# Reordered and paced start-up loads of the mixing stage (constants, input columns, first weight slabs, biases), with the input transposes and splits moved to match

A Trainium2 kernel in raw Bass, reviewed for correctness before it was run.

## The reference

~~~python
import jax, jax.numpy as jnp
from jax import lax
import numpy as np
D_MODEL = 2048
BATCH = 1
SEQ = 256
DEPTH = 1
GRID_W = 64
MIX_WIDTH = D_MODEL
CONV_WIDTH = MIX_WIDTH // 2
NA_HEADS = 16
NA_HEAD_DIM = (MIX_WIDTH - CONV_WIDTH) // NA_HEADS
NA_WIDTH = NA_HEADS * NA_HEAD_DIM
CONV_KERNEL = 31
WIN_ROWS_MAX = 8
WIN_COLS = 16
D_FF = 4 * D_MODEL
IN_COLS = 2 * CONV_WIDTH + 3 * NA_WIDTH
RMS_EPS = 1e-6
LN_EPS = 1e-5
NEG_INF = -1e30
def rms_norm(x, g):
    xf = x.astype(jnp.float32)
    y = xf * lax.rsqrt(jnp.mean(xf * xf, axis=-1, keepdims=True) + RMS_EPS)
    return (y * g.astype(jnp.float32)).astype(x.dtype)
def layer_norm(x, g, b):
    xf = x.astype(jnp.float32)
    mu = jnp.mean(xf, axis=-1, keepdims=True)
    xc = xf - mu
    var = jnp.mean(xc * xc, axis=-1, keepdims=True)
    y = xc * lax.rsqrt(var + LN_EPS) * g.astype(jnp.float32) + b.astype(jnp.float32)
    return y.astype(x.dtype)
def conformer_conv_group(a, gate, w_dw, b_dw, ln_g, ln_b):
    u = a * jax.nn.sigmoid(gate)
    u = lax.conv_general_dilated(
        u, w_dw[:, None, :].astype(u.dtype),
        window_strides=(1,),
        padding=[(CONV_KERNEL // 2, CONV_KERNEL // 2)],
        dimension_numbers=("NWC", "WIO", "NWC"),
        feature_group_count=CONV_WIDTH,
    ) + b_dw.astype(u.dtype)
    return jax.nn.silu(layer_norm(u, ln_g, ln_b))
def neighbourhood_attention_group(q, k, v, rpb):
    B, T, _ = q.shape
    rows = T // GRID_W
    kr = min(WIN_ROWS_MAX, rows)
    r = np.arange(rows)
    c = np.arange(GRID_W)
    row_start = np.clip(r - kr // 2, 0, rows - kr)
    row_idx = row_start[:, None] + np.arange(kr)[None, :]
    col_start = np.clip(c - WIN_COLS // 2, 0, GRID_W - WIN_COLS)
    col_mask = (c[None, :] >= col_start[:, None]) & (c[None, :] < col_start[:, None] + WIN_COLS)
    dr = row_idx - r[:, None] + (WIN_ROWS_MAX - 1)
    dc = np.clip(c[None, :] - c[:, None], -(WIN_COLS - 1), WIN_COLS - 1) + (WIN_COLS - 1)
    bias = rpb[:, dr[:, None, :, None], dc[None, :, None, :]].astype(jnp.float32)
    def to_grid(t):
        return t.reshape(B, rows, GRID_W, NA_HEADS, NA_HEAD_DIM)
    qg, kg, vg = to_grid(q), to_grid(k), to_grid(v)
    k_rows = kg[:, row_idx]
    v_rows = vg[:, row_idx]
    s = jnp.einsum("brwhd,brkvhd->bhrwkv", qg, k_rows,
                   preferred_element_type=jnp.float32) * (NA_HEAD_DIM ** -0.5)
    s = jnp.where(col_mask[:, None, :], s + bias, NEG_INF)
    p = jax.nn.softmax(s.reshape(B, NA_HEADS, rows, GRID_W, kr * GRID_W), axis=-1)
    p = p.reshape(s.shape).astype(v.dtype)
    o = jnp.einsum("bhrwkv,brkvhd->brwhd", p, v_rows)
    return o.reshape(B, T, NA_WIDTH)
def first_inputs(seed: int = 0) -> dict:
    key = jax.random.key(seed)
    ks = jax.random.split(key, 16)
    f32 = jnp.float32
    x = jax.random.normal(ks[0], (BATCH, SEQ, D_MODEL), f32)
    w_in = jax.random.normal(ks[1], (DEPTH, D_MODEL, IN_COLS), f32) * D_MODEL ** -0.5
    w_dw = jax.random.normal(ks[2], (DEPTH, CONV_KERNEL, CONV_WIDTH), f32) * CONV_KERNEL ** -0.5
    b_dw = jax.random.normal(ks[3], (DEPTH, CONV_WIDTH), f32) * 0.01
    conv_ln_g = 1.0 + 0.05 * jax.random.normal(ks[4], (DEPTH, CONV_WIDTH), f32)
    conv_ln_b = 0.01 * jax.random.normal(ks[5], (DEPTH, CONV_WIDTH), f32)
    rpb = 0.02 * jax.random.normal(ks[6], (DEPTH, NA_HEADS, 2 * WIN_ROWS_MAX - 1, 2 * WIN_COLS - 1), f32)
    w_out = jax.random.normal(ks[7], (DEPTH, MIX_WIDTH, D_MODEL), f32) * MIX_WIDTH ** -0.5
    w_up = jax.random.normal(ks[8], (DEPTH, D_MODEL, D_FF), f32) * D_MODEL ** -0.5
    w_down = jax.random.normal(ks[9], (DEPTH, D_FF, D_MODEL), f32) * D_FF ** -0.5
    pre_mix_g = 1.0 + 0.05 * jax.random.normal(ks[10], (DEPTH, D_MODEL), f32)
    post_mix_g = 1.0 + 0.05 * jax.random.normal(ks[11], (DEPTH, D_MODEL), f32)
    pre_mlp_g = 1.0 + 0.05 * jax.random.normal(ks[12], (DEPTH, D_MODEL), f32)
    post_mlp_g = 1.0 + 0.05 * jax.random.normal(ks[13], (DEPTH, D_MODEL), f32)
    return {"x": x, "w_in": w_in, "w_dw": w_dw, "b_dw": b_dw, "conv_ln_g": conv_ln_g,
            "conv_ln_b": conv_ln_b, "rpb": rpb, "w_out": w_out, "w_up": w_up, "w_down": w_down,
            "pre_mix_g": pre_mix_g, "post_mix_g": post_mix_g, "pre_mlp_g": pre_mlp_g,
            "post_mlp_g": post_mlp_g}
def first_block(x, w_in, w_dw, b_dw, conv_ln_g, conv_ln_b, rpb, w_out, w_up, w_down,
              pre_mix_g, post_mix_g, pre_mlp_g, post_mlp_g):
    splits = [CONV_WIDTH, 2 * CONV_WIDTH, 2 * CONV_WIDTH + NA_WIDTH, 2 * CONV_WIDTH + 2 * NA_WIDTH]
    for l in range(DEPTH):
        h = rms_norm(x, pre_mix_g[l])
        proj = h @ w_in[l]
        a, gate, q, k, v = jnp.split(proj, splits, axis=-1)
        yc = conformer_conv_group(a, gate, w_dw[l], b_dw[l], conv_ln_g[l], conv_ln_b[l])
        ya = neighbourhood_attention_group(q, k, v, rpb[l])
        mix = jnp.concatenate([yc, ya], axis=-1) @ w_out[l]
        x = x + rms_norm(mix, post_mix_g[l])
        h = rms_norm(x, pre_mlp_g[l])
        f = jnp.square(jax.nn.relu(h @ w_up[l])) @ w_down[l]
        x = x + rms_norm(f, post_mlp_g[l])
    return x
MLA_HEADS = 16
Q_LORA = 512
KV_LORA = 512
QK_NOPE = 128
QK_ROPE = 64
V_HEAD = 128
QK_HEAD = QK_NOPE + QK_ROPE
ROPE_THETA = 10000.0
Q_BLOCK = 128
SGU_WIDTH = D_MODEL
SGU_GROUPS = 8
SGU_GROUP_DIM = SGU_WIDTH // SGU_GROUPS
CHUNK = 128
PEER_HEADS = 8
N_KEYS = 128
N_EXPERTS = N_KEYS * N_KEYS
PEER_TOPK = 16
KEY_DIM = 128
TOKEN_BLOCK = 128
EPS = 1e-6
OFF_CQ = Q_LORA
OFF_CKV = OFF_CQ + KV_LORA
OFF_KPE = OFF_CKV + QK_ROPE
OFF_SGU = OFF_KPE + 2 * SGU_WIDTH
IN_COLS_2 = OFF_SGU + 2 * D_MODEL
def rmsnorm(x, g):
    xf = x.astype(jnp.float32)
    r = lax.rsqrt(jnp.mean(xf * xf, axis=-1, keepdims=True) + EPS)
    return (xf * r).astype(x.dtype) * g
def layernorm(x, g, b):
    xf = x.astype(jnp.float32)
    mu = jnp.mean(xf, axis=-1, keepdims=True)
    var = jnp.mean(jnp.square(xf - mu), axis=-1, keepdims=True)
    return ((xf - mu) * lax.rsqrt(var + EPS)).astype(x.dtype) * g + b
def rope(x, positions):
    d = x.shape[-1]
    freqs = ROPE_THETA ** (-jnp.arange(0, d, 2, dtype=jnp.float32) / d)
    ang = positions.astype(jnp.float32)[..., None] * freqs
    cos = jnp.cos(ang)[:, :, None, :].astype(x.dtype)
    sin = jnp.sin(ang)[:, :, None, :].astype(x.dtype)
    x1, x2 = x[..., : d // 2], x[..., d // 2 :]
    return jnp.concatenate([x1 * cos - x2 * sin, x1 * sin + x2 * cos], axis=-1)
def causal_block_attention(q, k, v):
    B, S, H, Dq = q.shape
    Dv = v.shape[-1]
    nb = S // Q_BLOCK
    qb = q.reshape(B, nb, Q_BLOCK, H, Dq).transpose(1, 0, 2, 3, 4)
    key_pos = jnp.arange(S)
    scale = Dq ** -0.5
    def one_block(args):
        q_blk, blk = args
        s = jnp.einsum("bqhd,bkhd->bhqk", q_blk, k).astype(jnp.float32) * scale
        q_pos = blk * Q_BLOCK + jnp.arange(Q_BLOCK)
        mask = q_pos[:, None] >= key_pos[None, :]
        s = jnp.where(mask[None, None], s, -jnp.inf)
        p = jax.nn.softmax(s, axis=-1).astype(v.dtype)
        return jnp.einsum("bhqk,bkhd->bqhd", p, v)
    o = lax.map(one_block, (qb, jnp.arange(nb)))
    return o.transpose(1, 0, 2, 3, 4).reshape(B, S, H * Dv)
def mla_branch(c_q, c_kv, k_pe, positions, g_q_a, w_uq, g_kv_a, w_ukv):
    B, S, _ = c_q.shape
    q = jnp.einsum("bsr,rhd->bshd", rmsnorm(c_q, g_q_a), w_uq)
    q = jnp.concatenate([q[..., :QK_NOPE], rope(q[..., QK_NOPE:], positions)], axis=-1)
    kv = jnp.einsum("bsr,rhd->bshd", rmsnorm(c_kv, g_kv_a), w_ukv)
    k_nope, v = kv[..., :QK_NOPE], kv[..., QK_NOPE:]
    k_pe = rope(k_pe[:, :, None, :], positions)
    k = jnp.concatenate([k_nope, jnp.broadcast_to(k_pe, (B, S, MLA_HEADS, QK_ROPE))], axis=-1)
    return causal_block_attention(q, k, v)
def sgu_branch(z, ln_g, ln_b, w_spatial, b_spatial):
    z = jax.nn.gelu(z)
    u, v = z[..., :SGU_WIDTH], z[..., SGU_WIDTH:]
    v = layernorm(v, ln_g, ln_b)
    B, S, _ = v.shape
    vg = v.reshape(B, S // CHUNK, CHUNK, SGU_GROUPS, SGU_GROUP_DIM)
    w = w_spatial * jnp.tril(jnp.ones((CHUNK, CHUNK), dtype=w_spatial.dtype))[None]
    mixed = jnp.einsum("gts,bcsgd->bctgd", w, vg) + b_spatial.T[None, None, :, :, None]
    return u * mixed.reshape(B, S, SGU_WIDTH)
def peer_ffn(h, w_pq, peer_keys, peer_u, peer_v):
    B, S, D = h.shape
    q = jnp.einsum("bsd,dhk->bshk", h, w_pq).reshape(B, S, PEER_HEADS, 2, KEY_DIM)
    sub = jnp.einsum("bshpk,hpnk->bshpn", q, peer_keys).astype(jnp.float32)
    s, i = lax.top_k(sub, PEER_TOPK)
    cand = (s[..., 0, :, None] + s[..., 1, None, :]).reshape(B, S, PEER_HEADS, PEER_TOPK * PEER_TOPK)
    cidx = (i[..., 0, :, None] * N_KEYS + i[..., 1, None, :]).reshape(B, S, PEER_HEADS, PEER_TOPK * PEER_TOPK)
    top_s, pos = lax.top_k(cand, PEER_TOPK)
    idx = jnp.take_along_axis(cidx, pos, axis=-1)
    gate = jax.nn.softmax(top_s, axis=-1).astype(h.dtype)
    nt = (B * S) // TOKEN_BLOCK
    hb = h.reshape(nt, TOKEN_BLOCK, D)
    ib = idx.reshape(nt, TOKEN_BLOCK, PEER_HEADS, PEER_TOPK)
    gb = gate.reshape(nt, TOKEN_BLOCK, PEER_HEADS, PEER_TOPK)
    def one_block(args):
        x_blk, i_blk, g_blk = args
        u = jnp.take(peer_u, i_blk, axis=0)
        a = jax.nn.gelu(jnp.einsum("td,thkd->thk", x_blk, u)) * g_blk
        v = jnp.take(peer_v, i_blk, axis=0)
        return jnp.einsum("thk,thkd->td", a, v)
    return lax.map(one_block, (hb, ib, gb)).reshape(B, S, D)
def second_inputs(seed: int = 0) -> dict:
    key = jax.random.key(seed)
    ks = jax.random.split(key, 24)
    f32 = jnp.float32
    nrm = lambda k, shape, scale: jax.random.normal(k, shape, f32) * scale
    gain = lambda k, shape: 1.0 + 0.05 * jax.random.normal(k, shape, f32)
    L = DEPTH
    x = jax.random.normal(ks[0], (BATCH, SEQ, D_MODEL), f32)
    offsets = jax.random.randint(ks[1], (BATCH, 1), 0, 4096, dtype=jnp.int32)
    positions = offsets + jnp.arange(SEQ, dtype=jnp.int32)[None, :]
    return {
        "x": x,
        "positions": positions,
        "g_norm1": gain(ks[2], (L, D_MODEL)),
        "w_in": nrm(ks[3], (L, D_MODEL, IN_COLS_2), D_MODEL ** -0.5),
        "g_q_a": gain(ks[4], (L, Q_LORA)),
        "w_uq": nrm(ks[5], (L, Q_LORA, MLA_HEADS, QK_HEAD), Q_LORA ** -0.5),
        "g_kv_a": gain(ks[6], (L, KV_LORA)),
        "w_ukv": nrm(ks[7], (L, KV_LORA, MLA_HEADS, QK_NOPE + V_HEAD), KV_LORA ** -0.5),
        "sgu_ln_g": gain(ks[8], (L, SGU_WIDTH)),
        "sgu_ln_b": nrm(ks[9], (L, SGU_WIDTH), 0.02),
        "w_spatial": nrm(ks[10], (L, SGU_GROUPS, CHUNK, CHUNK), CHUNK ** -0.5),
        "b_spatial": gain(ks[11], (L, SGU_GROUPS, CHUNK)),
        "b_gate": nrm(ks[12], (L, 2 * D_MODEL), 0.01),
        "w_out": nrm(ks[13], (L, D_MODEL, D_MODEL), D_MODEL ** -0.5),
        "g_norm2": gain(ks[14], (L, D_MODEL)),
        "w_peer_q": nrm(ks[15], (L, D_MODEL, PEER_HEADS, 2 * KEY_DIM), D_MODEL ** -0.5),
        "peer_keys": nrm(ks[16], (L, PEER_HEADS, 2, N_KEYS, KEY_DIM), KEY_DIM ** -0.5),
        "peer_u": nrm(ks[17], (L, N_EXPERTS, D_MODEL), D_MODEL ** -0.5),
        "peer_v": nrm(ks[18], (L, N_EXPERTS, D_MODEL), PEER_HEADS ** -0.5),
        "g_final": gain(ks[19], (D_MODEL,)),
    }
def second_block(x, positions, g_norm1, w_in, g_q_a, w_uq, g_kv_a, w_ukv, sgu_ln_g, sgu_ln_b,
              w_spatial, b_spatial, b_gate, w_out, g_norm2, w_peer_q, peer_keys, peer_u,
              peer_v, g_final):
    for l in range(DEPTH):
        h = rmsnorm(x, g_norm1[l])
        proj = h @ w_in[l]
        c_q = proj[..., :OFF_CQ]
        c_kv = proj[..., OFF_CQ:OFF_CKV]
        k_pe = proj[..., OFF_CKV:OFF_KPE]
        z_sgu = proj[..., OFF_KPE:OFF_SGU]
        gates = jax.nn.sigmoid(proj[..., OFF_SGU:] + b_gate[l])
        o_a = mla_branch(c_q, c_kv, k_pe, positions, g_q_a[l], w_uq[l], g_kv_a[l], w_ukv[l])
        o_b = sgu_branch(z_sgu, sgu_ln_g[l], sgu_ln_b[l], w_spatial[l], b_spatial[l])
        merged = gates[..., :D_MODEL] * o_a + gates[..., D_MODEL:] * o_b
        x = x + merged @ w_out[l]
        h2 = rmsnorm(x, g_norm2[l])
        x = x + peer_ffn(h2, w_peer_q[l], peer_keys[l], peer_u[l], peer_v[l])
    return rmsnorm(x, g_final)
def setup_inputs(seed=0):
    out = dict(first_inputs(seed))
    for name, value in second_inputs(seed + 1).items():
        if name != "x":
            out[name + "_2"] = value
    return out
def reference(
    x, w_in, w_dw, b_dw, conv_ln_g, conv_ln_b, rpb, w_out, w_up, w_down, pre_mix_g, post_mix_g,
    pre_mlp_g, post_mlp_g, positions_2, g_norm1_2, w_in_2, g_q_a_2, w_uq_2, g_kv_a_2, w_ukv_2,
    sgu_ln_g_2, sgu_ln_b_2, w_spatial_2, b_spatial_2, b_gate_2, w_out_2, g_norm2_2, w_peer_q_2,
    peer_keys_2, peer_u_2, peer_v_2, g_final_2,
):
    x = first_block(
        x, w_in, w_dw, b_dw, conv_ln_g, conv_ln_b, rpb, w_out, w_up, w_down, pre_mix_g,
        post_mix_g, pre_mlp_g, post_mlp_g,
    )
    return second_block(
        x, positions_2, g_norm1_2, w_in_2, g_q_a_2, w_uq_2, g_kv_a_2, w_ukv_2, sgu_ln_g_2,
        sgu_ln_b_2, w_spatial_2, b_spatial_2, b_gate_2, w_out_2, g_norm2_2, w_peer_q_2,
        peer_keys_2, peer_u_2, peer_v_2, g_final_2,
    )
_drawn_inputs = setup_inputs
def setup_inputs(seed=0):
    import zlib
    import numpy as np
    out = dict(_drawn_inputs(seed))
    spreads = {}
    factors = {'b_dw': 3.148,
     'conv_ln_b': 4.581,
     'rpb': 6.706,
     'g_norm1_2': 2.685,
     'g_q_a_2': 8.0,
     'g_kv_a_2': 5.564,
     'sgu_ln_g_2': 5.312,
     'sgu_ln_b_2': 26.381,
     'b_spatial_2': 3.853,
     'b_gate_2': 22.818,
     'g_norm2_2': 8.0}
    for name, (base, spread) in spreads.items():
        noise = np.random.default_rng([zlib.crc32(name.encode()), seed]).standard_normal(out[name].shape)
        drawn = base * np.exp(spread * noise) if base else spread * noise
        out[name] = __import__('jax').numpy.asarray(drawn.astype(out[name].dtype))
    for name, factor in factors.items():
        out[name] = (out[name] * factor).astype(out[name].dtype)
    return out
~~~

## The kernel before

This version passed the check below.

Parts that the change does not touch are left out, as marked.

~~~python
from contextlib import ExitStack
import concourse.bass as bass
import numpy as np
from concourse import mybir
F32 = mybir.dt.float32
F32R = mybir.dt.float32r
I32 = mybir.dt.int32
U32 = mybir.dt.uint32
U8 = mybir.dt.uint8
ACT = mybir.ActivationFunctionType
ALU = mybir.AluOpType
AX = mybir.AxisListType
P = 128
T = 256
NH = T // P
D = 2048
DC = D // P
CW = D // 2
CC = CW // P
TAPS = 31
PADT = T + TAPS - 1
HEADS, HD = 16, 64
GRID_W, WR, WC = 64, 8, 16
ROWS = T // GRID_W
FF = 4 * D
QUARTERS = FF // D
LORA, NOPE, ROPE, VH = 512, 128, 64, 128
QK = NOPE + ROPE
LC = LORA // P
GROUPS, GD = 8, 256
PH, NKEYS, TOPK = 8, 128, 16
PICKS = PH * TOPK
RING = 4
KPE_W = 256
U_FIRST = KPE_W - ROPE
U_TILE = (D - U_FIRST) // 4
GR = 8
NEG = -1e30
C_ID, C_NA, C_CAUSAL, C_TRIL, C_FREQ, C_IOTA = 0, 128, 384, 512, 640, 672
C_KEPT = 688
C_ALL = 800
VECS = [("pre_mix_g", DC), ("pre_mlp_g", DC), ("g_norm1_2", DC), ("g_norm2_2", DC), ("conv_ln_g", CC),
        ("conv_ln_b", CC), ("b_dw", CC), ("g_q_a_2", LC), ("g_kv_a_2", LC), ("b_spatial_2", GROUPS)]
VEC_AT = {}
# ... lines 45 to 48 left out
VEC_ROWS = _at
def shape_constants():
    c = np.zeros((P, C_ALL), np.float32)
    i, j = np.arange(P)[:, None], np.arange(P)[None, :]
# ... lines 53 to 75 left out
class Core:
    def __init__(self, nc, ctx):
# ... lines 78 to 82 left out
        def sem(name):
            return ctx.enter_context(nc.semaphore(name))
# ... lines 85 to 95 left out
        self.ps = ctx.enter_context(nc.psum_tensor("ps", [P, 8, 512], F32))
# ... lines 97 to 115 left out
    def new(self, *names):
        self.stage += 1
        sems = [self.nc.alloc_semaphore(f"{n}_{self.stage}") for n in names]
# ... lines 119 to 130 left out
    def reuse(self, block, old):
        for s in old:
            self.nc.release_semaphore(s)
# ... lines 134 to 145 left out
    def load_slab(self, sp, dma, tile, i, first=False):
# ... lines 147 to 149 left out
        if isinstance(src, tuple):
            for n in range(2):
                sp.dma_start(self.ring[:, i, :, n * T:(n + 1) * T], src[n]).then_inc(self.landed[i], 16)
            return
        sp.dma_start(self.ring[:, i, :, 0:src.shape[-1]], src).then_inc(self.landed[i], 16)
    def split_high(self, act, tile, i, w=512):
        act.wait_ge(self.landed[i], tile * 16 + (self.paired * 16 + 16))
        act.wait_ge(self.slabs_used, tile * RING + (i + 1))
        for two in (slice(0, 2), slice(2, 4)):
            self.nc.scalar.copy(self.wh[:, i % 2, two, 0:w], self.ring[:, i, two, 0:w]).then_inc(self.high_ready, 1)
    def split_high_part(self, act, tile, i, part):
        if part == 0:
            act.wait_ge(self.landed[i], tile * 16 + (self.paired * 16 + 16))
            act.wait_ge(self.slabs_used, tile * RING + (i + 1))
        two = slice(2 * part, 2 * part + 2)
# ... lines 165 to 340 left out
def residual_tile_stage(core, block, branch, eps, gain_name, junk, nexts=None, evacuate=None, next_w=512):
# ... lines 342 to 360 left out
    def _(pe):
# ... lines 362 to 368 left out
        def turn_first(half):
            pe.wait_ge(x_ready, half + 1)
            for c in range(4):
                nc.tensor.transpose(bank(c)[:, half * P:(half + 1) * P], x[:, half, c * P:(c + 1) * P],
                                    core.ident).then_inc(x_turned, 1)
        def row_block(i, k, halves=range(NH)):
            pe.wait_ge(x_low, 4 * i + k + 5 if i else 4 * halves[0] + k + 1)
# ... lines 376 to 504 left out
def mlp_stage(core, block, w_up, w_down, gain_row, gains, total, gained, nexts, scratch, junk, old):
# ... lines 506 to 509 left out
    NT = D // 512
# ... lines 511 to 515 left out
    with ExitStack() as local:
        core.local = local
        cleared, squared, turned, f_high, f_low, gains_in, added, summed, scaled = core.new(
            "cleared", "squared", "turned", "f_high", "f_low", "gain_rows_in", "quarters_added", "squares_summed",
            "branch_scaled")
        first_half_done, last_read, last_squared = core.new("first_half_done", "last_tile_read", "last_tile_squared")
        fh, fl, relu, square = core.scratch(scratch, ("fh", [P, DC, T], F32R), ("fl", [P, DC, T], F32R),
                                            ("relu", [P, 2, NH, 512]), ("square", [P, 2, NH, 512]))
# ... lines 524 to 539 left out
        def _(pe):
            def turn(q, n):
                pe.wait_ge(squared, q * (2 * NT) + 2 * n + 2)
                pe.wait_ge(f_low, q * (2 * NT) + 2 * n + 2)
                for half in range(NH):
                    for j in range(4):
                        last = nc.tensor.transpose(core.ps[:, 4 + half, j * P:(j + 1) * P],
                                                   square[:, n % 2, half, j * P:(j + 1) * P], core.ident)
                    last.then_inc(turned, 1)
            def quarter(q, first, last=False):
# ... lines 550 to 567 left out
        def _(act):
# ... lines 569 to 600 left out
            quarter(LAST, 0, True)
            nc.scalar.activation(core.small[:, 60:61], core.ident[:, 0:1], ACT.Sqrt)
            core.split_high(act, base + QUARTERS * 2 * NT, 0)
        @block.gpsimd
# ... lines 605 to 686 left out
def load_biases(sp, rpb, bias, biases_in, n):
    row, k = n // ROWS, n % ROWS
    half, r = row // (P // GRID_W), row % (P // GRID_W)
    src = bass.AP(rpb.tensor, (WR - 1 + k - row) * (2 * WC - 1) + WC - GRID_W,
# ... lines 691 to 693 left out
IN_TILES, MIX_TILES, PAIR_TILES = 10, 14, 8
EVEN_BY_ACT = 10
IN_SLABS, MIX_SLABS = IN_TILES * RING, MIX_TILES * RING
TAPS_FROM, TAPS_EACH = 8, 10
def mixing_slab(s):
    if s < IN_SLABS:
        return s // RING, s % RING
    j = s - IN_SLABS
    if j < 8:
        return IN_TILES + j // 2 % 2, 2 * (j // 4) + j % 2
    return IN_TILES + j // RING, j % RING
def last_mixing_slab(t):
    return max(s for s in range(MIX_SLABS) if mixing_slab(s)[0] == t)
def mixing_source(w_in, w_out, s):
    t, r = mixing_slab(s)
    if t < PAIR_TILES:
        at = (0 if t < 4 else 2 * CW) + t % 4 * T
        return tile_view(w_in, at, T)(r), tile_view(w_in, at + CW, T)(r)
    if t < IN_TILES:
        return tile_view(w_in, 4 * CW + (t - 8) * 512)(r)
    return tile_view(w_out, (t - IN_TILES) * 512)(r)
def mixing_stage(core, block, ins, nexts, b):
    nc, base, outs, x = core.nc, core.tiles, core.outs, core.x
    w_in, w_out, rpb, gain_row = (ins[n][0] for n in ("w_in", "w_out", "rpb", "post_mix_g"))
    core.ahead = 1
    const_in, gain_rows_in, rows_in, taps_in, rows_turned, rows_copied, taps_turned, taps_copied = core.new(
        "const_in", "first_rows_in", "rows_in", "taps_in", "rows_turned", "rows_copied", "taps_turned", "taps_copied")
    table_in, = core.new("table_in")
    x_in = core.new(*[f"x_in_{q}" for q in range(4)])
    x_turned, x_high, x_low, x_sums, mean_ready, x_rooted, factored = core.new(
        "x_turned", "x_high", "x_low", "x_sums", "mean_ready", "x_rooted", "factor_steps")
    ms, tmp, x_parts = core.small[:, 0:2], core.small[:, 4:6], core.small[:, 24:32]
    scale, side = HD ** -0.5, (TAPS - 1) // 2
    (upper_biases_in, lower_biases_in, windows_made, gates_ready, pads, ones_in, gated_turned, gated_laid, taps) = core.new(
        "upper_biases_in", "lower_biases_in", "windows_made", "gates_ready", "pads", "ones_in", "gated_turned", "gated_laid",
        "taps_done")
    (mean, centred, squared, var, var_in, rooted, normed, sig, affine, silu, c_high, c_low, stat_steps) = core.new(
        "mean", "centred", "squared", "var", "var_in", "rooted", "normed", "sigmoid", "affine", "silu_ready", "conv_high",
        "conv_low", "stat_steps")
    (qk_turned, qk_laid, scored, masked, exps, inverted, evened, evened_act, probs_turned, probs_laid, mixed, a_high, a_low) = core.new(
        "qk_turned", "qk_laid", "scored", "masks_and_peaks", "exps_ready", "inverted", "probs_even", "probs_even_by_act", "probs_turned",
        "probs_laid", "mixed", "attended_high", "attended_low")
    gains_in, summed, scaled = core.new("gain_rows_in", "squares_summed", "branch_scaled")
    first_half_done, last_squared = core.new("first_half_done", "last_tile_squared")
    first_taps, = core.new("first_taps")
    biases_in = (upper_biases_in, lower_biases_in)
    parts = core.small[:, 16:24]
    work = [(c, k) for c0 in range(0, CC, 2) for k in range(1, TAPS) for c in (c0, c0 + 1)]
    taps_slabs = -(-len(work) // TAPS_EACH)
    laid_at = [TAPS_FROM + (2 * (TAPS - 1) * (p + 1) - 1) // TAPS_EACH for p in range(CC // 2)]
    MEAN, VAR, ROOT = b.stat[:, 0, :], b.stat[:, 1, :], b.stat[:, 2, :]
    MIX_BANKS = (5, 4, 6, 7)
# ... lines 746 to 748 left out
        return core.slabs_used, base * RING + last_mixing_slab(t) + 3
    def bank(t, half):
        return core.ps[:, 2 * (t % 2) + half, :]
    def chunks(z, g):
        return z[:, 4 * g:4 * g + 4, :]
    def mix_bank(g):
        return core.ps[:, MIX_BANKS[g], :].rearrange("p (c t) -> p c t", c=2)
    def cols(t):
        return slice((t - IN_TILES) * 512, (t - IN_TILES + 1) * 512)
    def x_bank(c):
        return core.ps[:, 4 + c % 4, 0:T]
    def x_gain(c):
        return core.v("pre_mix_g", c)
    def head_biases(h, half):
        m = b.bias[:, h, half]
        return bass.AP(m.tensor, m.offset + GRID_W - 1, [list(m.ap[0]), [GRID_W, ROWS], [-1, GRID_W]])
    @block.sync
    def _(sp):
        def some_biases(n0, n):
            for k in range(n0, n0 + n):
                load_biases(sp, rpb, b.bias, biases_in, k)
        sp.dma_start(core.const[:], ins["shape_constants"][:, 0:C_KEPT]).then_inc(const_in, 16)
        x_rows = ins["x"][0].rearrange("(h p) d -> p h d", p=P)
        for s in range(RING):
            columns = slice(s * 512, (s + 1) * 512)
            sp.dma_start(x[:, :, columns], x_rows[:, :, columns]).then_inc(x_in[s], 16)
            core.load_slab(sp, lambda i: mixing_source(w_in, w_out, s), 0, s, first=True)
        some_biases(0, ROWS)
        for s in range(RING, MIX_SLABS):
            core.load_slab(sp, lambda i: mixing_source(w_in, w_out, s), base + s // RING, s % RING)
            if s < 2 * RING:
                some_biases(ROWS + 2 * (s - RING), 2)
            elif s < 3 * RING:
                some_biases(2 * ROWS + s - RING, 1)
            if s == IN_SLABS + RING:
                sp.wait_ge(silu, 2)
                sp.dma_start(b.gains[:], gain_row.partition_broadcast(P)).then_inc(gains_in, 16)
        for i in range(RING):
            core.load_slab(sp, nexts, base + MIX_TILES, i)
    @block.gpsimd
    def _(pool):
        nc.gpsimd.memset(b.ut[:, :, 0:side], 0.0).then_inc(pads, 1)
        nc.gpsimd.memset(b.ut[:, :, side + T:], 0.0).then_inc(pads, 1)
        nc.gpsimd.memset(b.ones[:], 1.0 / CW).then_inc(ones_in, 1)
        pool.wait_ge(const_in, 16)
        pool.wait_ge(pads, 2)
        pool.wait_ge(ones_in, 1)
        step = Steps(pool, windows_made)
        for odd in range(2):
            o = slice((1 - odd) * HD, (2 - odd) * HD)
            mine = core.const[o, C_ID + (1 - odd) * GRID_W:C_ID + (2 - odd) * GRID_W]
            reach = core.const[o, C_NA:C_NA + T]
            reach = bass.AP(reach.tensor, reach.offset + GRID_W - 1, [list(reach.ap[0]), [GRID_W, ROWS], [-1, GRID_W]])
            for n in range(2):
                z = b.qk[o, n, odd]
                step(nc.gpsimd.tensor_copy(z[:, 0].rearrange("p (r k) -> p r k", k=GRID_W),
                                           mine.unsqueeze(1).broadcast_to([HD, ROWS, GRID_W])))
                step(nc.gpsimd.tensor_copy(z[:, 1].rearrange("p (r k) -> p r k", k=GRID_W), reach))
        pool.wait_ge(mixed, len(MIX_BANKS))
    @block.tensor
    def _(pe):
        mm, turn = nc.tensor.matmul, nc.tensor.transpose
        def turn_x(q):
            pe.wait_ge(x_in[q], 16)
            for c in range(4 * q, 4 * q + 4):
                if c >= 4:
                    pe.wait_ge(x_low, c - 3)
                for half in range(NH):
                    last = turn(x_bank(c)[:, half * P:(half + 1) * P], x[:, half, c * P:(c + 1) * P], core.ident)
                last.then_inc(x_turned, 1)
        def turn_taps():
            pe.wait_ge(rows_in, 16 * (len(VECS) - 1))
            turn(core.ps[:, 3, 0:VEC_ROWS], b.vec_rows[:], core.ident[0:VEC_ROWS, 0:VEC_ROWS]).then_inc(rows_turned, 1)
            pe.wait_ge(taps_in, 16)
            for c in range(CC):
                last = turn(core.ps[:, 2, c * 32:c * 32 + TAPS], b.taps_rows[:, c * P:(c + 1) * P], core.ident[0:TAPS, 0:TAPS])
            last.then_inc(taps_turned, 1)
        def first_slab(i):
            for k in range(4):
                pe.wait_ge(x_low, 4 * i + k + 1)
                if k % 2 == 0:
                    pe.wait_ge(core.low_ready, 2 * i + k // 2 + 1)
                for half in range(NH):
                    hi, lo = (z[:, 4 * i + k, half * P:(half + 1) * P] for z in (core.th, core.tl))
                    wh, wl = core.wh[:, i % 2, k], core.wl[:, i % 2, k]
                    mm(bank(0, half), hi, wh, start=i == 0 and k == 0, stop=False)
                    mm(bank(0, half), hi, wl, start=False, stop=False)
                    last = mm(bank(0, half), lo, wh, start=False, stop=i == RING - 1 and k == 3)
                if k == 1 and i < 3:
                    turn_x(i + 1)
            last.then_inc(core.slabs_used, 1)
        def turn_gated(t):
            pe.wait_ge(*evacuated(t))
            pe.wait_ge(gated_laid, t)
            for c in range(2):
                for half in range(NH):
                    last = turn(core.ps[:, 4, c * T + half * P:c * T + (half + 1) * P],
                                b.raw[:, t % 2, half, T + c * P:T + (c + 1) * P], core.ident)
            last.then_inc(gated_turned, 1)
        def turn_heads(u):
            pe.wait_ge(*evacuated(4 + u // 2))
            pe.wait_ge(gated_laid, 4)
            pe.wait_ge(qk_laid, 4 * u)
            for c in range(2):
                for half in range(NH):
                    last = turn(core.ps[:, 4, c * T + half * P:c * T + (half + 1) * P],
                                b.raw[:, u // 2 % 2, half, c * T + u % 2 * P:c * T + (u % 2 + 1) * P], core.ident)
            last.then_inc(qk_turned, 1)
        def score(h):
            z = b.qk[:, h // 2 % 2, h % 2]
            pe.wait_ge(windows_made, 8)
# ... lines 860 to 865 left out
        def turn_probs(h):
            pe.wait_ge(*((evened_act, 2 * h + 2) if h < EVEN_BY_ACT else (evened, h - EVEN_BY_ACT + 1)))
            pe.wait_ge(probs_laid, h)
            for k in range(NH):
                for half in range(NH):
                    last = turn(core.ps[:, 6, k * T + half * P:k * T + (half + 1) * P],
                                b.s[:, h % 2, half, k * P:(k + 1) * P], core.ident)
            last.then_inc(probs_turned, 1)
        def weigh_values(g):
            pe.wait_ge(*evacuated(8 + g // 2))
            pe.wait_ge(probs_laid, 4 * g + 4)
            if g == 0:
                pe.wait_ge(masked, NH * HEADS)
            elif g == 1:
                pe.wait_ge(qk_laid, 2 * HEADS)
            elif g == 2:
                pe.wait_ge(probs_laid, HEADS)
            else:
                pe.wait_ge(var_in, 1)
            for h in range(4 * g, 4 * g + 4):
                at, c = h % 2 * HD, h // 2 % 2
                for k in range(NH):
                    last = mm(core.ps[at:at + HD, MIX_BANKS[g], c * T:(c + 1) * T], b.v[:, k, h * HD:(h + 1) * HD],
                              b.bias[:, h, k, :], start=k == 0, stop=k == NH - 1)
            last.then_inc(mixed, 1)
        def sum_conv(p):
            pe.wait_ge(ones_in, 1)
            pe.wait_ge(taps, 2 * (TAPS - 1) * (p + 1))
            for c in (2 * p, 2 * p + 1):
                last = mm(core.ps[:, 7, 0:T], b.ones[:], b.conv[:, c, :], start=c == 0, stop=c == CC - 1)
            if p == CC // 2 - 1:
                last.then_inc(mean, 1)
        def sum_squares():
            for c in range(CC):
                pe.wait_ge(squared, c // 4 + 1)
                last = mm(core.ps[:, 7, T:2 * T], b.ones[:], b.sq[:, c, :], start=c == 0, stop=c == CC - 1)
            last.then_inc(var, 1)
        pe.wait_ge(const_in, 16)
        pe.wait_ge(gain_rows_in, 16)
        turn(core.ps[:, 0, 0:DC], b.vec_rows[0:DC, :], core.ident[0:DC, 0:DC]).then_inc(rows_turned, 1)
        turn_x(0)
        for s in range(MIX_SLABS):
            t, r = mixing_slab(s)
            if r == 0:
                pe.wait_ge(core.outs_free, (t + outs) * 2 + 2)
            if s < RING:
                first_slab(s)
                if s == 1:
                    turn_taps()
                continue
            if s == RING:
                pe.wait_ge(rows_copied, 2)
                pe.wait_ge(taps_copied, 1)
            if t >= IN_TILES:
                pe.wait_ge(*((c_low, r + 1) if r < 2 else (a_low, 2 * (r - 1))))
            if s == MIX_SLABS - 1:
                multiply_last_slab(core, pe, base + s // RING, s % RING, 2 * (t % 2), core.th, core.tl, 4 * r, first_half_done)
                continue
            core.multiply_slab(pe, base + s // RING, s % RING, 2 * (t % 2), core.th, core.tl, 4 * r, r == 0, r == RING - 1)
# ... lines 925 to 939 left out
    def _(act):
        def x_high_part(q):
            act.wait_ge(rows_copied, 1)
            for c in range(4 * q, 4 * q + 4):
                act.wait_ge(x_turned, c + 1)
                nc.scalar.activation(core.th[:, c, :], x_bank(c), ACT.Copy, scale=x_gain(c)).then_inc(x_high, 1)
        def x_squares(q):
            act.wait_ge(x_in[q], 16)
            for half in range(NH):
                n = NH * q + half
# ... lines 950 to 953 left out
        for name, n in VECS:
            at = VEC_AT[name]
            src = ins[name][0]
            if len(src.shape) == 1:
                src = src.rearrange("(c p) -> c p", p=P)
            act.dma_start(b.vec_rows[at:at + n, :], src).then_inc(rows_in if at else gain_rows_in, 16)
        act.dma_start(b.taps_rows[:], ins["w_dw"][0]).then_inc(taps_in, 16)
        act.wait_ge(ones_in, 1)
        nc.scalar.activation(core.small[:, 60:61], b.ones[:, 0:1], ACT.Copy, scale=b.ones[:, 0:1]).then_inc(table_in, 1)
        def read_out(t):
# ... lines 964 to 966 left out
            for half in range(NH):
                f = core.factor[:, half:half + 1]
                if t < 4:
                    if t >= 2:
                        act.wait_ge(gated_turned, t - 1)
                    nc.scalar.activation(b.raw[:, t % 2, half, T:], bank(t, half)[:, T:], ACT.Sigmoid,
                                         scale=f).then_inc(gates_ready, 1)
                elif t < 8:
                    if t < 6:
                        act.wait_ge(gated_turned, t - 1)
# ... lines 977 to 982 left out
        def lay_gated(t):
# ... lines 984 to 986 left out
            if t == 0:
                act.wait_ge(pads, 2)
                act.wait_ge(rows_copied, 2)
                act.wait_ge(taps_copied, 1)
            act.wait_ge(gated_laid, t + 1)
            for c in (2 * t, 2 * t + 1):
# ... lines 993 to 1024 left out
                                     bias=core.v("conv_ln_b", c)).then_inc(sig, 1)
        def conv_high(g):
            act.wait_ge(silu, g + 1)
            nc.scalar.copy(chunks(core.th, g), chunks(b.conv, g)).then_inc(c_high, 1)
        def attended_high(g):
            act.wait_ge(mixed, g + 1)
            nc.scalar.copy(core.th[:, CC + 2 * g:CC + 2 * g + 2, :], mix_bank(g)).then_inc(a_high, 1)
        def square(t, half):
            if t > IN_TILES or half == 0:
                act.wait_ge(summed, t - IN_TILES)
            n = 4 * half + t - IN_TILES
            return nc.scalar.activation(b.junk[:, half, :], bank(t, half), ACT.Square, accum_out=parts[:, n:n + 1])
        def sums(t):
            act.wait_ge(*used(t))
            if t > IN_TILES:
                act.wait_ge(core.outs_free, (t + outs) * 2 + 4)
            square(t, 1).then_inc(summed, 1)
            act.wait_ge(scaled, t - IN_TILES + 1)
            square(t, 0).then_inc(core.outs_free, 1)
        for s in range(MIX_SLABS):
            core.paired = min(s // RING + 1, PAIR_TILES)
            if s in (0, 2, 3):
                x_high_part(max(s - 1, 0))
            core.split_high(act, base + s // RING, s % RING)
            if s == 2:
                x_squares(0)
            if s == 3:
                x_high_part(3)
                x_squares(1)
            if s == RING:
                x_squares(2)
                x_squares(3)
                act.wait_ge(mean_ready, 1)
                nc.scalar.activation(tmp, ms, ACT.Sqrt).then_inc(x_rooted, 1)
            if 25 <= s < 25 + HEADS:
                lay_probs(s - 25)
            if 24 <= s < 24 + EVEN_BY_ACT:
                even(s - 24)
            if s % RING == 0 and 0 < s <= IN_SLABS:
                read_out(s // RING - 1)
            if s in (7, 11, 15, 19):
                lay_gated(s // RING - 1)
            if 22 <= s < 38 and s % RING in (2, 3):
                lay_heads(2 * (s // RING - 5) + s % RING - 2)
            if s == laid_at[-1] + 2:
                squares_of_conv()
            if s == laid_at[-1] + 4:
                act.wait_ge(var_in, 1)
                nc.scalar.activation(ROOT, VAR, ACT.Sqrt).then_inc(rooted, 1)
# ... lines 1074 to 1084 left out
            if s in (47, 49, 53):
                sums({47: 10, 49: 11, 53: 12}[s])
        nc.scalar.activation(core.small[:, 60:61], core.ident[:, 0:1], ACT.Sqrt)
        core.split_high(act, base + MIX_TILES, 0)
    @block.vector
    def _(dve):
        tt = nc.vector.tensor_tensor
        def x_low_part(q):
            for c in range(4 * q, 4 * q + 4):
                dve.wait_ge(x_high, c + 1)
# ... lines 1095 to 1097 left out
        def copy_taps():
            dve.wait_ge(rows_turned, 2)
            nc.vector.tensor_copy(core.vec[:, DC:VEC_ROWS], core.ps[:, 3, DC:VEC_ROWS]).then_inc(rows_copied, 1)
            dve.wait_ge(taps_turned, 1)
            nc.vector.tensor_copy(b.wdw_t[:, :, 0:TAPS],
                                  core.ps[:, 2, 0:CC * 32].rearrange("p (c k) -> p c k", k=32)[:, :, 0:TAPS]).then_inc(taps_copied, 1)
        def x_factor():
            step = Steps(dve, factored)
# ... lines 1106 to 1111 left out
        nc.vector.memset(core.small[:, 9:10], 0.0).then_inc(core.outs_free, 4)
        dve.wait_ge(rows_turned, 1)
        nc.vector.tensor_copy(core.vec[:, 0:DC], core.ps[:, 0, 0:DC]).then_inc(rows_copied, 1)
        def gate(t):
            for half in range(NH):
# ... lines 1117 to 1129 left out
        def mask_and_peak(h):
            dve.wait_ge(scored, h + 1)
            if h == 0:
                for half in range(NH):
                    dve.wait_ge(biases_in[half], 16 * ROWS * NH)
            if h >= 2:
                dve.wait_ge(probs_turned, h - 1)
# ... lines 1137 to 1173 left out
                                        ALU.mult, ALU.add).then_inc(affine, 1)
        def swish():
            for g in range(2):
                dve.wait_ge(sig, 4 * g + 4)
                dve.wait_ge(affine, 4 * g + 4)
                tt(chunks(b.conv, g), chunks(b.conv, g), chunks(b.raw_sq, g), ALU.mult).then_inc(silu, 1)
        def conv_low(g):
            dve.wait_ge(c_high, g + 1)
            tt(chunks(core.tl, g), chunks(b.conv, g), chunks(core.th, g).bitcast(F32), ALU.subtract).then_inc(c_low, 1)
        def attended_low(g):
            dve.wait_ge(a_high, g + 1)
            c = slice(CC + 2 * g, CC + 2 * g + 2)
            tt(core.tl[:, c, :], mix_bank(g), core.th[:, c, :].bitcast(F32), ALU.subtract).then_inc(a_low, 1)
        def branch_scale(t):
            if t == IN_TILES:
                dve.wait_ge(gains_in, 16)
            dve.wait_ge(*used(t))
            tt(b.mix[:, 0, cols(t)], bank(t, 0), b.gains[:, cols(t)], ALU.mult).then_inc(scaled, 1)
            dve.wait_ge(summed, t - IN_TILES + 1)
            tt(b.mix[:, 1, cols(t)], bank(t, 1), b.gains[:, cols(t)], ALU.mult).then_inc(core.outs_free, 1)
        for s in range(MIX_SLABS):
            if s in (0, 2, 3):
                x_low_part(max(s - 1, 0))
            if s == IN_SLABS:
                conv_low(0)
            core.split_low(dve, base + s // RING, s % RING)
            if s == IN_SLABS:
                conv_low(1)
            if s == 3:
                x_low_part(3)
                copy_taps()
            if s == RING:
                x_factor()
            if s in (5, 9, 13, 17):
                gate(s // RING - 1)
            if s == laid_at[-1] + 4:
                variance()
            if 24 <= s < 24 + HEADS:
                even(s - 24)
            if 23 <= s < 23 + HEADS:
                mask_and_peak(s - 23)
            if TAPS_FROM <= s < TAPS_FROM + taps_slabs:
                some_taps((s - TAPS_FROM) * TAPS_EACH, min((s - TAPS_FROM + 1) * TAPS_EACH, len(work)))
            if s == laid_at[-1] + 2:
                centre()
            if s == laid_at[-1] + 4:
                deviation()
            if s == laid_at[-1] + 5:
                norm()
                scale_conv()
            if s == 39:
# ... lines 1225 to 1232 left out
    LAST_TILE = MIX_TILES - 1
# ... lines 1234 to 1264 left out
def latent_hooks(core, lat, ch, cl, kr, cos, sin, positions, junk, few):
# ... lines 1266 to 1273 left out
    (pos_in, sums, mean_ready, rooted, done, scaled, turned, high, low, angles, tables, kr_ready, kr_turned,
     kr_read) = core.new(
        "pos_in", "sums_ready", "mean_ready", "rooted", "dve_done", "normed", "turned", "high", "low",
        "angles", "tables", "kr_ready", "kr_turned", "kr_read")
# ... lines 1278 to 1281 left out
    ms, rf, tmp = core.small[:, 0:4], core.small[:, 4:8], core.small[:, 8:12]
    freq = core.const[:, C_FREQ:C_FREQ + 32]
    def bank(c):
        return core.ps[:, 4 + c % 4, 0:T]
# ... lines 1286 to 1309 left out
    def by_vector(dve, slab, step=[]):
# ... lines 1311 to 1324 left out
        if slab in (5, 6):
# ... lines 1326 to 1334 left out
            step(nc.vector.tensor_scalar(r[:], r[:], quarter * two_pi, None, ALU.add))
            ins = nc.vector.tensor_scalar(r[:], r[:], 3.1415925, -3.1415925, ALU.min, ALU.max)
            if quarter:
                ins.then_inc(angles, 1)
# ... lines 1339 to 1350 left out
    def by_tensor(pe, slab):
        if 5 <= slab < 9:
            pe.wait_ge(scaled, 4)
            for c in (2 * slab - 10, 2 * slab - 9):
                if c >= 4:
                    pe.wait_ge(low, c - 3)
                for half in range(NH):
                    last = nc.tensor.transpose(bank(c)[:, half * P:(half + 1) * P], lat[:, half, c * P:(c + 1) * P], core.ident)
                last.then_inc(turned, 1)
        if slab == 12:
            pe.wait_ge(kr_ready, 1)
            pe.wait_ge(low, 2 * LC)
            for half in range(NH):
                for first in (ROPE, 0):
                    last = nc.tensor.transpose(core.ps[0:ROPE + first, 4, half * P:(half + 1) * P],
                                               lat[:, half, 2 * LORA - first:], core.ident)
            last.then_inc(kr_turned, 1)
    return by_sync, by_scalar, by_vector, by_tensor
UQ_W = 384
# ... lines 1370 to 1377 left out
ROTATED_FROM, ROTATED_HEADS = 10, 8
ROTATIONS = NH * HEADS // ROTATED_HEADS
def latent_dense(core, block, source, ch, cl, q, kv, nexts, mix, cos, sin, t1_at, t2_at):
    nc, base, outs = core.nc, core.tiles, core.outs
    split, core.ahead = core.ahead, 1
    rotating, rotated = core.new("rotation_steps", "rotated")
    t1, = core.scratch(t1_at, ("rotation_a", [P, ROTATED_HEADS, 32]))
    t2, = core.scratch(t2_at, ("rotation_b", [P, ROTATED_HEADS, 32]))
# ... lines 1386 to 1439 left out
def sgu_hooks(core, u, v, w, g_rows, b_rows, w_in, g_in, b_in, scratch):
    nc = core.nc
    outs = core.outs
    (turned, w_ready, sums, sums_dve, centred, mean_ready, rooted, done, scaled, normed, mixed, read) = core.new(
        "turned", "w_ready", "sums_by_act", "sums_by_dve", "centred", "mean_ready", "rooted", "dve_done",
        "scaled", "normed", "mixed", "read")
    wt, junk = core.scratch(scratch, ("w_spatial_t", [P, GROUPS, P]), ("junk", [P, D]))
    mean, ms, rf, tmp = (core.small[:, k:k + 2] for k in (12, 14, 16, 18))
    tril = core.const[:, C_TRIL:C_TRIL + P]
    def columns(g):
        return slice(g * GD, (g + 1) * GD)
    def by_tensor(pe, slab):
        if slab == 0:
            pe.wait_ge(w_in, 16)
            for g in range(GROUPS):
                last = nc.tensor.transpose(core.ps[:, 4 + g // 4, (g % 4) * P:(g % 4 + 1) * P], w[:, g, :], core.ident)
            last.then_inc(turned, 1)
        if slab in (6, 7, 10, 11):
# ... lines 1458 to 1527 left out
def gates_and_heads_stage(core, block, source, b_gate, q, kv, kr, rotated, masks, ob, nexts, scratch, few, z_th, z_tl):
# ... lines 1529 to 1536 left out
    with ExitStack() as local:
        core.local = local
        (b_in0, b_in1, opened, scaled, merged, stepped, qk_copied, qr_copied, masked, peaked, exps, probs_copied,
         inverted, normed, masks_made, z_turned, z_high, z_low) = core.new(
            "b_piece_in0", "b_piece_in1", "gates_open", "scaled", "merged", "heads_stepped", "qk_copied", "qr_copied", "masked",
            "peaks_ready", "probs_ready", "probs_copied", "inverted", "normed", "masks_made", "z_turned", "z_high", "z_low")
# ... lines 1543 to 1712 left out
        def _(pool):
            pool.wait_ge(rotated, ROTATIONS)
            nc.gpsimd.memset(masks[:, P:2 * P], 0.0).then_inc(masks_made, 1)
            for b in (0, 2):
                nc.gpsimd.tensor_copy(masks[:, b * P:(b + 1) * P], core.const[:, C_CAUSAL:C_CAUSAL + P]).then_inc(masks_made, 1)
        @block.vector
        def _(dve):
# ... lines 1720 to 1787 left out
PICK_PARTS = (best_keys, best_pairs, experts_of_pairs)
EARLY_UNITS = 4
PICK_DOTS = 128
LATE_DOT = 232
PE_ROWS = tuple(range(4, 119, 3))
EXPONENTS_BEHIND = 24
PE_LAG = 7
def gather_row(nc, p, n, peer_u):
    nc.gpsimd.indirect_dma_start(
        p.rows[:, n % GR, :], None, peer_u, bass.IndirectOffsetOnAxis(ap=p.index[:, n:n + 1], axis=0)
    ).then_inc(p.landed[n % GR], 16)
def out_and_queries_stage(core, block, w_out, w_queries, gain_rows, keys_in_dram, x_home, peer_u, p, z, z_th, z_tl):
    nc, base, outs = core.nc, core.tiles, core.outs
# ... lines 1801 to 1807 left out
    with ExitStack() as local:
# ... lines 1809 to 1834 left out
        def _(pe):
            def turn_x(q):
                pe.wait_ge(core.outs_free, (q + outs) * 2 + 6)
                for c in range(4 * q, 4 * q + 4):
# ... lines 1839 to 2018 left out
def peer_stage(core, block, p, peer_u, peer_v, counts, gain, out):
    nc = core.nc
    UNITS, KB, SLOTS, HALF = NH * PH, 1024, 6, D // 2
    PIECE, WHOLE, SPLIT = 896, 640, 512
    SUMMED = WHOLE + SPLIT
    PARTS = ((0, WHOLE // 2), (WHOLE // 2, WHOLE // 2), (WHOLE, SPLIT))
    X_ADDED_BEFORE = 3 * NKEYS // 4
    APART = NKEYS - 2
    v_rows = peer_v.rearrange("(a b) d -> a b d", a=NKEYS)
    v_pieces = peer_v.rearrange("e (c n) -> (e c) n", c=2)
    with ExitStack() as local:
# ... lines 2030 to 2126 left out
        def _(dve):
# ... lines 2128 to 2161 left out
            def dot(n):
                dve.wait_ge(landed[n % GR], n // GR * 16 + 16)
                k = by_order.index(n)
                if k:
# ... lines 2166 to 2255 left out
        def _(pe):
            mm = nc.tensor.matmul
            def turn(half):
# ... lines 2259 to 2264 left out
                pe.wait_ge(weighted, half + 1)
                nc.tensor.transpose(core.ps[:, 6, 2 * P:3 * P], weight[:, half_of(half)], core.ident).then_inc(turned, 1)
            def spread(g, half, i):
                n = half * P + i
# ... lines 2269 to 2320 left out
            def dot_by_tensor(i, n):
                pe.wait_ge(landed[n % GR], n // GR * 16 + 16)
                turn_row(rows[:, n % GR, :], 4 * i + 4)
                if i >= 2:
# ... lines 2325 to 2352 left out
        def _(act):
# ... lines 2354 to 2447 left out
            for m in range(NKEYS):
# ... lines 2449 to 2453 left out
                nc.scalar.copy(v_split[:, m % 2, 0, :], slabs[:, m % SLOTS, WHOLE:]).then_inc(split_high, 1)
            nc.scalar.activation(core.small[:, 60:61], core.ident[:, 0:1], ACT.Sqrt).then_inc(distant, 1)
            def square(half, q, side):
                n = side.shape[-1]
# ... lines 2458 to 2480 left out
def build(nc, ins, out):
    with ExitStack() as ctx:
        core = Core(nc, ctx)
        KB = 1024
# ... lines 2485 to 2603 left out
_INS = ["x", "w_in", "w_dw", "b_dw", "conv_ln_g", "conv_ln_b", "rpb", "w_out", "w_up", "w_down", "pre_mix_g",
# ... lines 2605 to 2607 left out
def kernel(**inputs):
# ... lines 2609 to 2614 left out
    for name in _INS:
# ... lines 2616 to 2620 left out
        ins[name] = nc.dram_tensor(f"in_{name}", a.shape, _mybir.dt.from_np(a.dtype), kind="ExternalInput").ap()
    arrays["shape_constants"] = shape_constants()
    ins["shape_constants"] = nc.dram_tensor("shape_constants", (P, C_ALL), F32, kind="ExternalInput").ap()
    for name in ("peer_u_2", "peer_v_2"):
        assert ins[name].shape[0] == 1
    out = nc.dram_tensor("out", (1, T, D), F32, kind="ExternalOutput").ap()
# ... lines 2627 to 2630 left out
~~~

## The change

The change aims to start the first matrix products sooner. It loads only the identity up front, brings in each quarter of x and each weight slab in the order of need with waits on the sync queue between them, and moves the remaining constants and all bias loads behind the first slabs. The tensor engine transposes x quarters 1 to 3 behind chosen chunks of the first two slabs. ScalarE and VectorE split each quarter just before the slab that uses it.

~~~diff
--- before.py
+++ after.py
@@ -715,10 +715,10 @@
 def mixing_stage(core, block, ins, nexts, b):
     nc, base, outs, x = core.nc, core.tiles, core.outs, core.x
     w_in, w_out, rpb, gain_row = (ins[n][0] for n in ("w_in", "w_out", "rpb", "post_mix_g"))
     core.ahead = 1
-    const_in, gain_rows_in, rows_in, taps_in, rows_turned, rows_copied, taps_turned, taps_copied = core.new(
-        "const_in", "first_rows_in", "rows_in", "taps_in", "rows_turned", "rows_copied", "taps_turned", "taps_copied")
+    ident_in, const_in, gain_rows_in, rows_in, taps_in, rows_turned, rows_copied, taps_turned, taps_copied = core.new(
+        "identity_in", "const_in", "first_rows_in", "rows_in", "taps_in", "rows_turned", "rows_copied", "taps_turned", "taps_copied")
     table_in, = core.new("table_in")
     x_in = core.new(*[f"x_in_{q}" for q in range(4)])
     x_turned, x_high, x_low, x_sums, mean_ready, x_rooted, factored = core.new(
         "x_turned", "x_high", "x_low", "x_sums", "mean_ready", "x_rooted", "factor_steps")
@@ -766,21 +766,26 @@
     def _(sp):
         def some_biases(n0, n):
             for k in range(n0, n0 + n):
                 load_biases(sp, rpb, b.bias, biases_in, k)
-        sp.dma_start(core.const[:], ins["shape_constants"][:, 0:C_KEPT]).then_inc(const_in, 16)
+        sp.dma_start(core.ident, ins["shape_constants"][:, C_ID:C_ID + P]).then_inc(ident_in, 16)
         x_rows = ins["x"][0].rearrange("(h p) d -> p h d", p=P)
         for s in range(RING):
+            if s == 1:
+                sp.wait_ge(x_in[0], 16)
+            elif s:
+                sp.wait_ge(core.landed[s - 1], 16)
             columns = slice(s * 512, (s + 1) * 512)
             sp.dma_start(x[:, :, columns], x_rows[:, :, columns]).then_inc(x_in[s], 16)
+            if s:
+                sp.wait_ge(x_in[s], 16)
             core.load_slab(sp, lambda i: mixing_source(w_in, w_out, s), 0, s, first=True)
-        some_biases(0, ROWS)
+        sp.wait_ge(core.landed[2], 2 * 16)
+        sp.dma_start(core.const[:, P:], ins["shape_constants"][:, P:C_KEPT]).then_inc(const_in, 16)
         for s in range(RING, MIX_SLABS):
             core.load_slab(sp, lambda i: mixing_source(w_in, w_out, s), base + s // RING, s % RING)
-            if s < 2 * RING:
-                some_biases(ROWS + 2 * (s - RING), 2)
-            elif s < 3 * RING:
-                some_biases(2 * ROWS + s - RING, 1)
+            if s < RING + ROWS * ROWS:
+                some_biases(s - RING, 1)
             if s == IN_SLABS + RING:
                 sp.wait_ge(silu, 2)
                 sp.dma_start(b.gains[:], gain_row.partition_broadcast(P)).then_inc(gains_in, 16)
         for i in range(RING):
@@ -822,8 +827,9 @@
             pe.wait_ge(taps_in, 16)
             for c in range(CC):
                 last = turn(core.ps[:, 2, c * 32:c * 32 + TAPS], b.taps_rows[:, c * P:(c + 1) * P], core.ident[0:TAPS, 0:TAPS])
             last.then_inc(taps_turned, 1)
+        turned_behind = {(0, 0): 1, (0, 3): 2, (1, 1): 3}
         def first_slab(i):
             for k in range(4):
                 pe.wait_ge(x_low, 4 * i + k + 1)
                 if k % 2 == 0:
@@ -833,10 +839,10 @@
                     wh, wl = core.wh[:, i % 2, k], core.wl[:, i % 2, k]
                     mm(bank(0, half), hi, wh, start=i == 0 and k == 0, stop=False)
                     mm(bank(0, half), hi, wl, start=False, stop=False)
                     last = mm(bank(0, half), lo, wh, start=False, stop=i == RING - 1 and k == 3)
-                if k == 1 and i < 3:
-                    turn_x(i + 1)
+                if (i, k) in turned_behind:
+                    turn_x(turned_behind[i, k])
             last.then_inc(core.slabs_used, 1)
         def turn_gated(t):
             pe.wait_ge(*evacuated(t))
             pe.wait_ge(gated_laid, t)
@@ -899,9 +905,9 @@
             for c in range(CC):
                 pe.wait_ge(squared, c // 4 + 1)
                 last = mm(core.ps[:, 7, T:2 * T], b.ones[:], b.sq[:, c, :], start=c == 0, stop=c == CC - 1)
             last.then_inc(var, 1)
-        pe.wait_ge(const_in, 16)
+        pe.wait_ge(ident_in, 16)
         pe.wait_ge(gain_rows_in, 16)
         turn(core.ps[:, 0, 0:DC], b.vec_rows[0:DC, :], core.ident[0:DC, 0:DC]).then_inc(rows_turned, 1)
         turn_x(0)
         for s in range(MIX_SLABS):
@@ -1042,15 +1048,14 @@
             act.wait_ge(scaled, t - IN_TILES + 1)
             square(t, 0).then_inc(core.outs_free, 1)
         for s in range(MIX_SLABS):
             core.paired = min(s // RING + 1, PAIR_TILES)
-            if s in (0, 2, 3):
-                x_high_part(max(s - 1, 0))
+            if s < RING:
+                x_high_part(s)
             core.split_high(act, base + s // RING, s % RING)
             if s == 2:
                 x_squares(0)
             if s == 3:
-                x_high_part(3)
                 x_squares(1)
             if s == RING:
                 x_squares(2)
                 x_squares(3)
@@ -1191,17 +1196,16 @@
             tt(b.mix[:, 0, cols(t)], bank(t, 0), b.gains[:, cols(t)], ALU.mult).then_inc(scaled, 1)
             dve.wait_ge(summed, t - IN_TILES + 1)
             tt(b.mix[:, 1, cols(t)], bank(t, 1), b.gains[:, cols(t)], ALU.mult).then_inc(core.outs_free, 1)
         for s in range(MIX_SLABS):
-            if s in (0, 2, 3):
-                x_low_part(max(s - 1, 0))
+            if s < RING:
+                x_low_part(s)
             if s == IN_SLABS:
                 conv_low(0)
             core.split_low(dve, base + s // RING, s % RING)
             if s == IN_SLABS:
                 conv_low(1)
             if s == 3:
-                x_low_part(3)
                 copy_taps()
             if s == RING:
                 x_factor()
             if s in (5, 9, 13, 17):
~~~

## The check

The check is the build for the chip, then a run in the instruction-level simulator with its race detector on. The run must end, and the outputs must be finite and agree with the reference within bounds. The ways it can end:

A. it passes
B. a data race: two accesses to the same memory (SBUF, PSUM or DRAM) that nothing orders, a PSUM bank conflict among them
C. a semaphore race: a wait that different increments can meet, or an increment or clear that is not ordered with a wait and can change what the wait sees
D. deadlock or hang: instructions wait on each other for ever, whether the build finds the cycle, the simulator stops, or the run times out
E. NaN or inf turns up in an output or on the way
F. wrong values: finite, but they differ from the reference by more than the check allows
G. a read of memory that was never written or still holds another tile's data, or an access out of bounds
H. the build refuses the kernel: no space, an operand or instruction that the hardware rules do not allow, or a check of the builder such as low-precision accumulation
I. the chip stops the program with an error

## The review, before the run

**Pacing waits on `landed` (least trusted).** For s = 0..3, `mixing_slab(s)` gives tile 0, which is below `PAIR_TILES`. `mixing_source` therefore returns a tuple, and `load_slab` starts two DMAs, each with `.then_inc(self.landed[i], 16)`. A first slab thus brings `landed[i]` to 32. The consumer agrees: `split_high` with `paired` = 1 waits for 0 + 16 + 16 = 32.

The new loop waits `sp.wait_ge(core.landed[s - 1], 16)` at s = 2 (`landed[1]`) and s = 3 (`landed[2]`). Both DMAs of the slab are in flight and nothing orders their completions. Either can meet the 16, and the other increment then arrives unordered with the wait. On the chip, the Trainium skill's DMA page says that two in-flight DMAs sharing a semaphore can meet such a count with pieces of each.

No data depends on this wait, so values would survive, but a detector that asks which increment satisfies a wait has a clear case. The visible DMA waits elsewhere ask for the full outstanding total: `rows_in`, the biases, and `landed` in `split_high`. The later `sp.wait_ge(core.landed[2], 2 * 16)` is unambiguous.

**Identity read by GpSimd.** `core.ident` is now filled by its own DMA on `ident_in`, and `const_in` covers only `core.const[:, P:]`. PE waits on `ident_in`. The pool block still waits only on `const_in`, yet `mine = core.const[o, C_ID + ...]` lies in columns 0 to 127, which are the identity.

SP never waits on `ident_in`; its chain before the second constant DMA holds only `x_in` and `landed`. The only link is that the identity DMA was issued earlier on the same queue. The DMA page says completion is not FIFO per issuing engine. This is a second real ordering hole. It comes later in time than the `landed[1]` wait, because pool reads the identity only after the `landed[2]` wait and one more DMA.

**Deadlock.**
- SP's new waits are all on its own DMAs, and the first four loads need no consumer, so SP cannot block on compute.
- `turn_x(1)` after (0,0) needs `x_low` 1..4, which `x_low_part(0)` supplies.
- `turn_x(2)` after (0,3) needs `x_low` 5..8. These come from part 1 at s = 1, fed by `turn_x(1)`, and the splits of slab 0 precede them without needing more from PE.
- `turn_x(3)` after (1,1) needs 9..12, from part 2 at s = 2 after slab 1's splits. Those splits need no PE progress past slab 0.
- Part 3 at s = 3 needs `x_turned` 13..16, already issued at (1,1).

There is no cycle.

**PSUM.** `x_bank(c)` cycles through banks 4 to 7, and `x_low` ≥ c − 3 guards each reuse. First-slab products use banks 0 and 1, taps use 2 and 3. Nothing new overlaps.

**`slabs_used`.** At (0,3) `last` is still the matmul when `turn_x(2)` is emitted, since `turn_x` has its own `last`. The increment lands on the right instruction.

**Biases.** `some_biases(s - RING, 1)` runs for s = 4..19, which is n = 0..15. Each half gets 8 loads, hence 128, matching `16 * ROWS * NH`. `mask_and_peak` first runs at s = 23, after all are issued.

**Shapes.** 128 identity columns plus 560 (`P:C_KEPT`) make 688. Source and destination agree.

**Later constant readers.** `score` waits `windows_made` 8, which follows `const_in`, so PE and what follows it are ordered after the tail of the constants.

**Numerics.** The products and their accumulation order are unchanged; only transposes and splits move.

If the simulator treats DMAs of one queue as ordered, both holes close and the version passes. The separate semaphores for `gain_rows_in` and each `x_in` suggest the code was not written on that assumption. The ambiguous wait comes first in time.

A 0.23, B 0.29, C 0.41, D 0.03, E 0.01, F 0.01, G 0.01, H 0.01, I 0.00

Forecast: C

## The result

The version failed with a semaphore race.

~~~text
SemaphoreRace: SP (I-93) waits for semaphore $101 slab_landed1 >= 16, which can be met by SP (I-90) (incremented it to 16) and also by SP (I-91) (incremented it to 32): on hardware the wait may pass after either.
~~~

## The repair

A later version passed the same check. Against the failing version:

~~~diff
--- before.py
+++ after.py
@@ -766,20 +766,18 @@
     def _(sp):
         def some_biases(n0, n):
             for k in range(n0, n0 + n):
                 load_biases(sp, rpb, b.bias, biases_in, k)
         sp.dma_start(core.ident, ins["shape_constants"][:, C_ID:C_ID + P]).then_inc(ident_in, 16)
         x_rows = ins["x"][0].rearrange("(h p) d -> p h d", p=P)
         for s in range(RING):
             if s == 1:
                 sp.wait_ge(x_in[0], 16)
-            elif s:
-                sp.wait_ge(core.landed[s - 1], 16)
             columns = slice(s * 512, (s + 1) * 512)
             sp.dma_start(x[:, :, columns], x_rows[:, :, columns]).then_inc(x_in[s], 16)
             if s:
                 sp.wait_ge(x_in[s], 16)
             core.load_slab(sp, lambda i: mixing_source(w_in, w_out, s), 0, s, first=True)
         sp.wait_ge(core.landed[2], 2 * 16)
         sp.dma_start(core.const[:, P:], ins["shape_constants"][:, P:C_KEPT]).then_inc(const_in, 16)
         for s in range(RING, MIX_SLABS):
             core.load_slab(sp, lambda i: mixing_source(w_in, w_out, s), base + s // RING, s % RING)
~~~

## Why

**The lines at fault.** The change adds pacing to the sync queue's first loop:

`elif s:`
`sp.wait_ge(core.landed[s - 1], 16)`

The count 16 would be right if a first slab arrived in one DMA. It arrives in two. For s = 0 to 3, `mixing_slab(s)` returns tile 0, which is below `PAIR_TILES`, so `mixing_source` returns a pair of views. `load_slab` takes its `isinstance(src, tuple)` branch and starts one DMA per half, each with `.then_inc(self.landed[i], 16)`.

**The order of events.**
- At s = 1, SP starts the two halves of slab 1. They take `landed[1]` from 0 to 16 and from 16 to 32.
- SP waits for neither half to complete before the next trip begins.
- At s = 2, SP waits for `landed[1]` ≥ 16 with both halves outstanding.

This is the tool's message: `slab_landed1 >= 16`, met by I-90 (`incremented it to 16`) and also by I-91 (`incremented it to 32`). The s = 2 trip holds the only printed SP wait on `landed[1]` for 16. The s = 3 trip has the same form on `landed[2]`. The message names only the earlier one.

**Why the other printed waits on these semaphores are sound.** With `paired` = 1 and tile 0, `split_high` waits for 0 + (1 · 16 + 16) = 32, the sum of both halves. `sp.wait_ge(core.landed[2], 2 * 16)` also asks for the full 32. Only the total leaves a single meaning.

**What the repair does.** It deletes the two `elif` lines and changes nothing else, so those lines are the fault and their removal is the remedy. Every line printed in the repair besides them is context.

The repair is a cure and does not merely silence the check. The deleted wait protected no data. The DMA behind it writes `x[:, :, columns]`, while the slab lands in `core.ring`, and the printed readers of the ring keep their own wait for 32. What goes is some pacing: x quarters 2 and 3 no longer queue behind the previous slab. The waits on `x_in` and the full wait on `landed[2]` stay. Raising the count to `2 * 16` would keep the pacing and remove the ambiguity as well; that form was not run.

**What has nothing to do with the failure.** The split of the constants into `ident_in` and `const_in`, the new places of `turn_x`, the reordered `x_high_part` and `x_low_part`, and the moved bias loads are all still in the version that passed.

**What the evidence does not settle.** The pool block still reads identity columns through `core.const[o, C_ID + ...]` after waiting on `const_in` and not on `ident_in`, and the repaired version passed with that. The run does not say by what rule the checker accepts it. Nor does any run show how much start-up time the deleted pacing was worth.

## On a chip

On the chip the wait could pass on a mixture of completions from the two halves, as the Trainium skill's DMA page describes for two DMAs in flight on one semaphore. By the code the harm would be to pacing only: SP would issue the next x load a little early, into memory that slab 1 does not use, and `split_high` still waits for 32. No chip run is shown.

## The review in hindsight

The review was right. The deciding step was to follow `mixing_source` into the tuple branch of `load_slab`, count two increments of 16, and set the new wait for 16 beside the 32 that `split_high` expects.

Two statements around it are weaker. It called the pool read of the identity "a second real ordering hole", and gave B 0.29, without working out how many DMA engines each transfer uses. Both constant transfers span 128 partitions. By the Trainium skill's DMA page that gives 16 engines each, and every engine's semaphore increment lands only after that engine's earlier writes. A full `const_in` would then cover the identity as well. The example given with the warning the review drew on is of a later transfer that uses fewer engines. The passing version keeps this read.

It also wrote that if DMAs of one queue count as ordered, "both holes close". The message lists the two increments as 16 and then 32 and still objects that the wait may pass after either, so the checker did not count these two DMAs of one queue as ordered.

## What to carry to other kernels

When a wait is added on an existing semaphore, count every increment that can be outstanding at that point, including those inside a helper that may start more than one DMA. Where they come from DMAs whose completions nothing orders, wait for the full total: a smaller count can be met by different transfers, and the checker refused it here although the wait was there only for pacing. A later DMA's semaphore is not by itself proof that an earlier DMA has landed: that depends on the queue and the engines each of the two uses, which have to be worked out, while a wait on the earlier DMA's own semaphore needs no such argument.
